# A change to a kernel

A Trainium2 kernel in raw Bass. Each change is traced through the code before it is run; then its result is given, and at the end why.

## The inputs

From the reference program:

~~~python
D_MODEL = 1024
BATCH = 1
SEQ = 512
DEPTH = 2
DEC_BATCH = 8
DEC_SEQ = 1
PAST_LEN = 2048
PAGE_SIZE = 128
N_MIXERS = 2
N_MLA_LAYERS = (DEPTH + 1) // 2
N_POOL_LAYERS = DEPTH // 2
EPS = 1e-6
N_HEADS = 8
QK_NOPE_DIM = 128
QK_ROPE_DIM = 64
V_HEAD_DIM = 128
Q_LORA_RANK = 384
KV_LORA_RANK = 256
CACHE_ROW = KV_LORA_RANK + QK_ROPE_DIM
ROPE_THETA = 10000.0
ATTN_SCALE = (QK_NOPE_DIM + QK_ROPE_DIM) ** -0.5
Q_BLOCK = 128
POOL_WINDOWS = (2, 4, 8, 16)
POOL_GROUPS = len(POOL_WINDOWS)
POOL_GROUP_DIM = D_MODEL // POOL_GROUPS
POOL_STATE_LEN = max(POOL_WINDOWS) - 1
PEER_HEADS = 8
PEER_N_KEYS = 128
PEER_N_EXPERTS = PEER_N_KEYS * PEER_N_KEYS
PEER_TOPK = 16
PEER_QUERY_DIM = 256
PEER_HALF = PEER_QUERY_DIM // 2
PEER_BLOCK = 128
PAGE_POOL_NUM = 5
PAGE_POOL_DEN = 4
kernel_name = 'hybrid_mla_pool_peer_adaln_step'
~~~

The reference program's inputs, by name, type and shape:

~~~text
x_prompt: float32 [1, 512, 1024]
x_sample: float32 [8, 1, 1024]
c_prompt: float32 [1, 1024]
c_sample: float32 [8, 1024]
cache_mla: float32 [1, 160, 128, 320]
state_pool: float32 [1, 8, 15, 1024]
page_table: int32 [8, 16]
norm_mix: float32 [2, 1024]
norm_ffn: float32 [2, 1024]
w_ada: float32 [2, 1024, 6144]
b_ada: float32 [2, 6144]
w_mla_in: float32 [1, 1024, 704]
g_q_lat: float32 [1, 384]
g_kv_lat: float32 [1, 256]
w_uq: float32 [1, 384, 1536]
w_uk: float32 [1, 256, 8, 128]
w_uv: float32 [1, 256, 8, 128]
g_qn_nope: float32 [1, 128]
g_qn_rope: float32 [1, 64]
g_kn_nope: float32 [1, 128]
g_kn_rope: float32 [1, 64]
w_mla_out: float32 [1, 1024, 1024]
w_pool: float32 [1, 4, 256, 256]
pool_scale: float32 [1, 1024]
w_peer_q: float32 [2, 1024, 2048]
peer_subkeys: float32 [2, 8, 2, 128, 128]
peer_u: float32 [2, 16384, 1024]
peer_v: float32 [2, 16384, 1024]
~~~

## The kernel

This version passes the check below. Parts that the changes do not touch are left out, as marked.

~~~python
from contextlib import ExitStack
import numpy as np
import concourse.bass as bass
from concourse import mybir
F32 = mybir.dt.float32
U32 = mybir.dt.uint32
I32 = mybir.dt.int32
ALU = mybir.AluOpType
ACT = mybir.ActivationFunctionType
AX_X = mybir.AxisListType.X
P = 128
D = 1024
# ... lines 13 to 17 left out
PAST = 2048
PAGE = 128
NPG = PAST // PAGE
DEPTH = 2
EPS = 1e-6
NH = 8
NOPE, ROPE, VD = 128, 64, 128
QH = NOPE + ROPE
QL, KL = 384, 256
QLC, KLC = QL // P, KL // P
ROW = KL + ROPE
ZW = QL + KL + ROPE
# ... lines 30 to 47 left out
UNIT = ADA // 4
UGRP = UNIT // 4
# ... lines 50 to 53 left out
def shape_constants():
    inv = (10000.0 ** (-np.arange(0, ROPE, 2) / ROPE)).astype(np.float32)
# ... lines 56 to 58 left out
    rot = np.zeros((P, NT + 1, 2, ROPE), np.float32)
# ... lines 60 to 79 left out
def decoder_step(nc, T, O):
    ctx = ExitStack()
    with ctx:
        def sb(name, shape, dt=F32):
            return ctx.enter_context(nc.sbuf_tensor(name, shape, dt))
        sems = {}
        def sem(name):
            if name not in sems:
                sems[name] = ctx.enter_context(nc.semaphore(name))
            return sems[name]
        ada_rows = nc.dram_tensor("ada_rows", (DEPTH, NC, ADA), F32, kind="Internal").ap()
        W = 12240
        x_tok = sb("x_tok", [P, NT + 1, D])
        big = sb("big", [P, 16384])
        ring = sb("ring", [P, 8, D])
        mod_mix = sb("mod_mix", [P, 3, D])
        mod_smp = sb("mod_smp", [P, 3, D])
        hT = sb("hT", [P, DC * P])
        hbuf = sb("hbuf", [P, 3, D])
        work = sb("work", [P, W])
        small = sb("small", [P, 2 * P + SROWS + NS + TOPK + HALF])
        tiny = sb("tiny", [P, 64])
        newton = sb("newton", [P, 48])
        ones = sb("ones", [P, P])
        ident = small[:, 0:P]
# ... lines 105 to 121 left out
        w_ukT = region(big, NH * KL, 16384).rearrange("p (h n) -> p h n", h=NH)
# ... lines 123 to 126 left out
        rows = region(work, (NT + 1) * ROW, W).rearrange("p (t n) -> p t n", t=NT + 1)
# ... lines 128 to 135 left out
        rot = sb("rot", [P, 2, ROPE])
        spare = mod_smp[:, :, :].rearrange("p m n -> p (m n)")
# ... lines 138 to 150 left out
        def mod_pieces(u, g):
            at, end, out = u * UNIT + g * UGRP, u * UNIT + (g + 1) * UGRP, []
            while at < end:
                k_ = at // D
                stop = min(end, (k_ + 1) * D)
# ... lines 156 to 159 left out
        rots = spare[:, rot_at:rot_at + NT * 2 * ROPE].rearrange("p (t a b) -> p t a b", t=NT, a=2)
        rot_of = lambda t: rots[:, t] if t < NT else rot[:, :, :]
        z_of = lambda t: z if t < NT else z_s
        h_of = lambda t: hbuf[:, 0, :] if t < NT else hbuf[:, 2, :]
        qs_of = lambda t: qs if t < NT else qs_s
        ks_of = lambda t: ks if t < NT else ks_s
        oT = hbuf[:, 2, :]
# ... lines 167 to 176 stand in the diff
        q_rot = keep[0:ROPE, 128:192]
        qnT_s = keep[:, 192:256]
        s_own = keep[0:1, 192:256]
        pos[0] = 0
        mod_ffn = region(work, 3 * D, W).rearrange("p (m n) -> p m n", m=3)
        h_keep = region(work, D, W)
        gain = h_keep
        diag = region(work, 2 * GRP * HALF, W).rearrange("p (b j n) -> p b j n", b=2, j=GRP)
        chosen = region(work, 2 * 2 * TOPK, W).rearrange("p (a k s) -> p a k s", a=2, k=2)
        work_slot = region(work, 2 * D, W)
        cached_all = region(work, 13 * ROW, W)
# ... lines 188 to 195 stand in the diff
        gate_s = region(work, TOPK // 2, W)
        vals = region(work, 2 * TOPK, W)
        idx = region(work, 2 * TOPK, W).bitcast(U32)
        idxf2 = [region(work, 2 * TOPK, W)]
# ... lines 200 to 211 left out
        kss = region(big, NPG * NH, 16384)
        krn = region(big, NPG * NH, 16384)
        krt = region(big, NPG * NH, 16384)
        sc_s = region(big, (NPG + 1) * NH, 16384).rearrange("p (g h) -> p g h", g=NPG + 1)
        ps_s = region(big, (NPG + 1) * NH, 16384).rearrange("p (g h) -> p g h", g=NPG + 1)
        ctx_s = region(big, KLC * NH * NS, 16384).rearrange("p (c h s) -> p c h s", c=KLC, h=NH)
        oT_s = region(big, NH * NS, 16384)
        pages = region(big, NS * NPG, 16384)[0:1].bitcast(I32)
# ... lines 220 to 246 left out
        hid_rep = mod_smp[:, 0:2, :]
# ... lines 248 to 252 left out
        pb = [ctx.enter_context(nc.psum_tensor(f"bank{i}", [P, 512], F32)) for i in range(8)]
# ... lines 254 to 294 left out
        page_turn, tail = {}, {}
        t_ = 2
        for r_ in range(NS):
            for g_ in range(NPG):
                while t_ in busy or t_ + 1 in busy:
                    t_ += 1
# ... lines 301 to 307 stand in the diff
        rank_turn = {ranks[k][0:2]: k for k in ranks if ranks[k][2] == 3}
        def pages_till(t):
            return sum(1 for k in page_turn if k < t)
        def scores_till(t):
            return sum(1 for q in range(NT) for h in range(PH) if head_turn(q, h) - 3 < t)
# ... lines 313 to 338 left out
        def _(sp):
            w = Turns(sp, "sp")
            def ld(dst, src, name):
                sp.dma_start(dst, src).then_inc(sem(name), 16)
            ld(small[:, :], T["small"], "consts_in")
            ld(hbuf[:, 0, 0:DC * NC].rearrange("p (c n) -> p c n", c=DC), T["cT"].rearrange("(c p) n -> p c n", p=P), "c_in")
            def mods(dst, l, first, who, n, norm, gain_=hT):
                for m, k in ((0, 1), (1, 0), (2, 2)):
                    cols = slice((first + k) * D, (first + k + 1) * D)
# ... lines 348 to 350 left out
            def sample_mods(l, first):
                for m, k in ((0, 1), (1, 0), (2, 2)):
                    ld(mod_smp[0:NS, m, :], ada_rows[l, 0:NS, (first + k) * D:(first + k + 1) * D], "smp_mods_in")
            def ada_slices(a, b):
                for n in range(a, b):
# ... lines 356 to 360 left out
                    if c < DC:
                        ld(ada_slot[n % ADA_SLOTS], T["w_ada"][l, c * P:(c + 1) * P, cols], f"ada_w_in{n % ADA_SLOTS}")
                    else:
                        ld(ada_slot[n % ADA_SLOTS][0:1, :], T["b_ada"][l:l + 1, cols], f"ada_w_in{n % ADA_SLOTS}")
# ... lines 365 to 367 left out
            mix_w = ((w_in, T["w_mla_in"][0]), (w_uq, T["w_uq"][0]), (w_uk, T["w_uk"][0].rearrange("c h d -> c (h d)")),
                     (w_uv, T["w_uv"][0].rearrange("c h d -> c (h d)")))
# ... lines 370 to 372 left out
            ld(x_tok[0:NS, NT, :], T["x_sample"].rearrange("b s d -> (b s) d"), "x_in0")
            ada_slices(ADA_SLOTS, NSLICE + 3)
            ld(x_tok[:, 0, :], T["x_prompt"][0, 0:P, :], "x_in0")
            sp.wait_ge(sem("c_act"), 1)
            ld(ks, T["norm_mix"][0].partition_broadcast(P), "x_in0")
# ... lines 378 to 383 left out
            for a, size in (("g_q_lat", QL), ("g_kv_lat", KL), ("g_kn_rope", ROPE), ("g_qn_nope", NOPE), ("g_qn_rope", ROPE), ("g_kn_nope", NOPE)):
                ld(gain_all[:, o:o + size], T[a][0].partition_broadcast(P), "gains_in")
                o += size
            ld(rot[:, :, :], T["rot"].rearrange("p (t a b) -> p t a b", t=NT + 1, a=2)[:, NT], "rot_in")
            ld(rots, T["rot"].rearrange("p (t a b) -> p t a b", t=NT + 1, a=2)[:, 0:NT], "rot_in")
# ... lines 389 to 393 left out
            for t in range(1, NT):
                ld(x_tok[:, t, :], T["x_prompt"][0, t * P:(t + 1) * P, :], "x_in")
# ... lines 396 to 398 left out
            ld(w_ukT, T["w_ukT"], "w_ukT_in")
            ada_slices(more + 3 * ADA_SLOTS, UNITS * NSLICE)
            for i, t in enumerate(mla_order):
                w.next("row_ready")
                n = tokens(t)
                if t < NT:
                    ld(O["rows_p"][0, 0, t * P:(t + 1) * P, :], rows[:, t, :], "rows_out")
                else:
                    ld(O["rows_s"].rearrange("l b s n -> (l b s) n"), rows[0:NS, NT, :], "rows_out")
                if i == 2:
                    w.next("own_ready")
                    ld(own_dram, tiny[0:NS, 40:48], "own_out")
# ... lines 411 to 413 left out
                    ld(w_out, T["w_mla_out"][0].rearrange("(c p) n -> p c n", p=P), "out_w_in")
                if i == NT:
                    sp.wait_ge(sem("hT_ps"), NT + 1)
                    for m, k in ((0, 1), (1, 0)):
                        ld(mod_first[:, m, :], ada_rows[0, NC - 1, (3 + k) * D:(4 + k) * D].partition_broadcast(P), "first_in")
            def load_head(l, i, h):
                ld(wk[i % 2], T["wk"][l, h], f"wk_in{i % 2}")
            sp.wait_ge(sem("z_ps"), NT + 1)
# ... lines 422 to 432 stand in the diff
            def sample_rows(l, first, norm):
                for m, k in ((0, 1), (1, 0), (2, 2)):
                    ld(mod_row[0:NS, m, :], ada_rows[l, 0:NS, (first + k) * D:(first + k + 1) * D], "smp_mods_in")
                ld(gain_row[0:NS, :], norm.partition_broadcast(NS), "smp_mods_in")
            def turn(t):
# ... lines 438 to 448 left out
                for n in (S0, S1):
                    for h in range(PH):
                        i = NT * PH + (n - S0) * PH + h
                        if t == smp_open[n] + 2 + 3 * h:
                            if h >= 2:
                                sp.wait_ge(sem("smp_sco_ps"), (n - S0) * PH + h - 1)
                            elif n == S0:
                                sp.wait_ge(sem("smp_out_ps"), 5)
                            else:
# ... lines 458 to 466 stand in the diff
                if t == -5:
                    sp.wait_ge(sem("x_mixed"), NT)
                    ld(pages, T["page_table"].rearrange("(a s) g -> a (s g)", a=1), "table_in")
                    mods(mod_ffn, 0, 3, "prompt", P, T["norm_ffn"][0], gain)
                    sp.wait_ge(sem("rows_out"), 16 * (NT + 1))
                    sp.wait_ge(sem("own_out"), 16)
# ... lines 473 to 479 stand in the diff
                    w.next("mods_set")
                    for m, k in ((0, 1), (1, 0)):
                        ld(mod_ffn[:, m, :], ada_rows[1, NC - 1, (3 + k) * D:(4 + k) * D].partition_broadcast(P), "mods_in")
                    ld(gain, T["norm_ffn"][1].partition_broadcast(P), "mods_in")
                if t == 70:
                    w.next("mods_set")
                for n in mix_at:
                    if t == mix_at[n] - 11:
# ... lines 488 to 490 left out
                        ld(hid[n % 4], T["norm_mix"][1].partition_broadcast(P), "mods_in")
                        sp.wait_ge(sem("sco_ps"), n // 2 * PH)
                        pooling_weights()
                    if t == mix_at[n] - 1:
                        sp.wait_ge(sem("choice_set"), n // 2 * 2 * PH)
                        ld(mod_pool[:, 2, :], ada_rows[1, NC - 1, 2 * D:3 * D].partition_broadcast(P), "pool_gain_in")
                        ld(gain_pool, T["pool_scale"][0].partition_broadcast(P), "pool_gain_in")
                    if t == mix_at[n] + 2:
                        w.next("mods_set")
                if t == out_turn - 2:
                    sp.wait_ge(sem("sco_ps"), NT * PH)
                    sp.wait_ge(sem("ctx_ps"), NS)
                    ld(w_uv_late, T["w_uv"][0].rearrange("(c p) h d -> p c (h d)", p=P), "smp_w_in0")
                    ld(mod_row[0:NS, 2, :], ada_rows[0, 0:NS, 2 * D:3 * D], "smp_gate_in")
                for i in range(4):
                    if t == out_turn - 2 + 2 * i:
                        if i:
                            sp.wait_ge(sem("smp_out_ps"), i)
                        ld(w_out_late[i], T["w_mla_out"][0, 2 * i * VD:2 * (i + 1) * VD].rearrange("(h p) n -> p h n", p=P), f"smp_w_in{(i + 1) % 2}")
# ... lines 510 to 512 left out
                if t == mix_at[6] + 4:
                    sp.wait_ge(sem("h_mix"), 4)
                    ld(O["pst_p"][0, 0], hid[3][P - STATE:P, :], "pst_out")
                if t == smp_open[S0] - 2:
                    sp.wait_ge(sem("smp_added"), 1)
                    sample_rows(0, 3, T["norm_ffn"][0])
                if t == opens[6] + 40:
                    sp.wait_ge(sem("smp_sco_ps"), PH)
                    pooling_weights()
                    ld(pool_gain_s[0:NS], T["pool_scale"][0].partition_broadcast(NS), "gain_s_in")
                    ld(state[0:NS * STATE], T["state_pool"].rearrange("l b r d -> (l b r) d"), "state_in")
                if t == opens[7] + 1:
                    sp.wait_ge(sem("x_routed"), 8)
                    sample_rows(1, 0, T["norm_mix"][1])
                if t == opens[7] + 4:
                    sp.wait_ge(sem("h_mix"), 5)
                    ld(O["pst_s"][0, :, STATE - 1, :], hid_s[0:NS, :], "pst_out")
                if t == opens[7] + 9:
                    sp.wait_ge(sem("x_pooled"), NT + 1)
                    sample_rows(1, 3, T["norm_ffn"][1])
                for n in (4, 5, 6, 7):
                    if t == opens[order[order.index(n) + 1]] + 1:
                        sp.wait_ge(sem("x_routed"), order.index(n) + 1)
                        ld(O["y_p"][0, (n - NT) * P:(n - NT + 1) * P, :], x_tok[:, n - NT, :], "y_out")
# ... lines 537 to 539 left out
            ld(O["y_s"].rearrange("b s d -> (b s) d"), x_tok[0:NS, NT, :], "y_out")
# ... lines 541 to 544 left out
        def _(pe):
            w = Turns(pe, "pe")
            mm = pe.matmul
# ... lines 548 to 551 left out
            def ada_slices(count):
                for _ in range(count):
# ... lines 554 to 562 left out
                    for g in range(4):
                        last = mm(ada_bank(u)[g * UROWS:(g + 1) * UROWS, 0:UGRP], cact[:, c, :] if c < DC else ones[0:1, 0:UROWS],
# ... lines 565 to 571 left out
            def spread_mods(u):
                pe.wait_ge(sem("ada_row"), u + 1)
                for j, (u_, g) in enumerate(spread_groups):
# ... lines 575 to 578 left out
                    mm(pb[2 + j % 3 * 2][:, 0:UGRP], ident[:, g * UROWS + NS:g * UROWS + NS + 1].to_broadcast([P, P]),
                       ada_stage[u], start=True, stop=True).then_inc(sem("bc_ps"), 1)
                    if j < SMP_GROUPS:
                        if j >= 3:
                            pe.wait_ge(sem("smp_dve"), j - 2)
                        mm(pb[3 + j % 3 * 2][0:NS, 0:UGRP], ident[:, g * UROWS:g * UROWS + NS],
# ... lines 585 to 590 left out
            def transpose_h(t, hb):
                n = tokens(t)
                w.next("h_ready")
                for c in range(DC):
                    k = c if n == NS else c % 4
                    last = pe.transpose(pb[4 + (c // 4 if n == P else 0)][:, k * n:k * n + n], hb[0:n, c * P:(c + 1) * P],
                                        ident[0:n, 0:n])
                last.then_inc(sem("hT_ps"), 1)
                ada_point()
            def latents(i):
# ... lines 601 to 612 left out
                for half in range(2):
                    if half:
                        ada_point()
                    for c in range(DC):
                        last = mm(pb[4 + half][0:n, 0:ZW // 2], hT[:, c * n:(c + 1) * n], w_in[:, c, half * ZW // 2:(half + 1) * ZW // 2],
                                  start=(c == 0), stop=(c == DC - 1))
                last.then_inc(sem("z_ps"), 1)
            def project(i):
# ... lines 621 to 632 left out
                for c in range(QLC):
                    pe.transpose(zq[:, c * n:(c + 1) * n], z_of(t)[0:n, c * P:(c + 1) * P], ident[0:n, 0:n])
                for c in range(KLC):
                    pe.transpose(zk[:, c * n:(c + 1) * n], rows[0:n, t, c * P:(c + 1) * P], ident[0:n, 0:n])
                pe.transpose(zk[0:ROPE, KLC * n:KLC * n + n], rows[0:n, t, KL:ROW], ident[0:n, 0:n])\
# ... lines 638 to 642 left out
                for b in range(3):
                    for c in range(QLC):
                        mm(pb[(2, 3, 6)[b]][0:n, :], cqT[:, c, 0:n], w_uq[:, c, b * 512:(b + 1) * 512], start=(c == 0), stop=(c == QLC - 1))
                ada_point()
                for b in range(2):
                    for c in range(KLC):
                        last = mm(pb[b][0:n, :], latT[:, c, 0:n], w_uk[:, c, b * 512:(b + 1) * 512], start=(c == 0), stop=(c == KLC - 1))
                last.then_inc(sem("qk_ps"), 1)
                if t < NT:
# ... lines 652 to 655 left out
                    for b, bank in enumerate(value_bank(t)):
                        for c in range(KLC):
                            last = mm(bank[:, :], latT[:, c, :], w_uv[:, c, b * 512:(b + 1) * 512], start=(c == 0), stop=(c == KLC - 1))
                    last.then_inc(sem("value_ps"), 1)
                ada_point()
            def turn_heads(i):
# ... lines 662 to 667 left out
                for h in range(NH):
                    pe.transpose(pb[(4 if i == 1 else 6) + h // 4][:, h % 4 * P:(h % 4 + 1) * P], q3[:, h, 0:NOPE], ident)
                    pe.transpose(pb[h // 4][0:ROPE, h % 4 * P:(h % 4 + 1) * P], q3[:, h, NOPE:QH], ident)
                    last = pe.transpose(pb[2 + h // 4][:, h % 4 * P:(h % 4 + 1) * P], ks[:, h * NOPE:(h + 1) * NOPE], ident)
                last.then_inc(sem("qkT_ps"), 1)
                ada_point()
            def sample_absorb():
# ... lines 675 to 679 left out
                for h in range(NH):
                    pe.transpose(pb[4][:, h * NS:(h + 1) * NS], q3[:, h, 0:NOPE], ident[0:n, 0:n])
                    last = pe.transpose(pb[5][0:ROPE, h * NS:(h + 1) * NS], q3[:, h, NOPE:QH], ident[0:n, 0:n])
# ... lines 683 to 685 left out
                for c in range(KLC):
                    for h in range(NH):
                        last = mm(pb[2][:, (c * NH + h) * NS:(c * NH + h + 1) * NS], w_ukT[:, h, c * P:(c + 1) * P],
# ... lines 689 to 691 left out
            def attend(t):
# ... lines 693 to 698 left out
                def scores(h):
                    bank = score_bank(h)
                    mm(bank[:, 0:keys], qnT[:, h * P:(h + 1) * P], knT[:, h, 0:keys], start=True, stop=False)
                    mm(bank[:, t * P:keys], ident, causal, start=False, stop=False)
                    mm(bank[:, 0:keys], qrT[0:ROPE, h * P:(h + 1) * P], krT[0:ROPE, 0:keys], start=False, stop=True)\
                        .then_inc(sem("s_ps"), 1)
                def probs_T(h):
                    w.next("p_norm")
                    for k in range(t + 1):
                        last = pe.transpose(pb[2 + h % 2 * 4][:, k * P:(k + 1) * P], probs[h % 3][:, k * P:(k + 1) * P], ident)
                    last.then_inc(sem("pT_ps"), 1)
                def head_out(h):
# ... lines 711 to 717 left out
                    for c in range(t + 1):
                        last = mm(pb[4 + h // 4][:, h % 4 * P:(h % 4 + 1) * P], values[c][:, h * VD:(h + 1) * VD],
# ... lines 720 to 728 left out
            def mix_out(t, b):
                if t == 0 and b == 0:
                    w.next("out_w_in", 16)
                for h in range(NH):
                    if h % 4 == 0 and b == 0:
                        pe.wait_ge(sem(f"o_ready{h // 4}"), t + 1)
                    last = mm(pb[4 + b][:, :], oT[:, h * P:(h + 1) * P], w_out[:, h, b * 512:(b + 1) * 512],
# ... lines 736 to 756 left out
            def turn_page(r, g):
                t = page_at[r, g] - 1
                no = r * NPG + g
                if g % PGRP == 0:
                    pe.wait_ge(sem(f"page_in{g // PGRP}"), 16 * PGRP * (r + 1))
# ... lines 762 to 774 stand in the diff
                       start=(c == 0), stop=(c == KLC - 1), skip_group_check=True)
                mm(pb[6][:, at + 8:at + 16], cachedT[0:ROPE, 2 * P:3 * P], q_rot[:, r * NH:(r + 1) * NH],
                   start=True, stop=True, skip_group_check=True)
                project_half(r, g, 0)
            def project_half(r, g, half):
                no = r * NPG + g
                if no:
                    pe.wait_ge(sem(f"k_squares{half}"), no)
                pe.wait_ge(sem("hT2_ready"), hiddens_till(page_at[r, g]))
                for c in range(KLC):
                    last = mm(pb[2 + half][:, :], cachedT[:, c * P:(c + 1) * P], w_uk[:, c, half * 512:(half + 1) * 512],
                              start=(c == 0), stop=(c == KLC - 1))
# ... lines 787 to 793 stand in the diff
            def context(r):
                pe.wait_ge(sem("p_sum"), r + 1)
# ... lines 796 to 806 stand in the diff
            def sample_heads():
                pe.wait_ge(sem("ctx_ready"), NS)
                pe.wait_ge(sem("smp_w_in0"), 16)
                for h in range(NH):
                    for c in range(KLC):
                        last = mm(pb[6][:, h * NS:(h + 1) * NS], w_uv_late[:, c, h * VD:(h + 1) * VD], ctx_s[:, c, h, :],
                                  start=(c == 0), stop=(c == KLC - 1))
                last.then_inc(sem("smp_out_ps"), 1)
            def sample_out(i):
                if i == 0:
                    pe.wait_ge(sem("smp_o_ready"), 1)
                    pe.wait_ge(sem("k_squares1"), NS * NPG)
                pe.wait_ge(sem(f"smp_w_in{(i + 1) % 2}"), 16 * (i // 2 + 1 + i % 2))
                for b in range(2):
                    for h in range(2):
                        last = mm(pb[2 + b][0:NS, :], oT_s[:, (2 * i + h) * NS:(2 * i + h + 1) * NS], w_out_late[i][:, h, b * 512:(b + 1) * 512],
                                  start=(i == 0 and h == 0), stop=(i == 3 and h == 1))
                last.then_inc(sem("smp_out_ps"), 1)
            def pool(n):
# ... lines 826 to 835 left out
                for c in range(DC):
                    ch = slice(c * P, (c + 1) * P)
                    if s:
                        out = pb[2][:, c * NS:(c + 1) * NS]
                        mm(out, state[0:NS * STATE, ch], bd[0:NS * STATE, 3, c // 2, 0:NS], start=True, stop=False)
                        last = mm(out, hb[0:NS, ch], bd[0:NS, 3, c // 2, NS:2 * NS], start=False, stop=True)
                    else:
                        out = pb[2 + c // 4][:, c % 4 * P:(c % 4 + 1) * P]
                        if n > 4:
                            mm(out, (h_keep if n == 6 else hid[(n - 1) % 4])[:, ch], bd[:, 2, c // 2, :], start=True, stop=False)
                        last = mm(out, hb[:, ch], bd[:, min(n - 4, 1), c // 2, :], start=(n == 4), stop=True)
                last.then_inc(sem("dT_ps"), 1)
            def pool_map(n):
# ... lines 849 to 852 left out
                for g in range(4):
                    for a in range(2):
                        c = 2 * g + a
                        last = mm(pb[g // 2][0:m, g % 2 * GD:(g % 2 + 1) * GD], dT[:, c * m:(c + 1) * m], w_pool[:, c, :],
                                  start=(a == 0), stop=(a == 1))
                last.then_inc(sem("map_ps"), 1)
                if n % 2:
                    w.mark(pe.transpose(pb[2][0:1, 0:1], ident[0:1, 0:1], ident[0:1, 0:1]), "mix_w_free")
            def hidden_T(n):
                m = outs_of(n)
                w.next("h_ready")
                if n < S0:
# ... lines 865 to 868 left out
                    for c in range(DC):
                        last = pe.transpose(pb[2 + c // 4][:, c % 4 * P:(c % 4 + 1) * P], hid[n % 4][:, c * P:(c + 1) * P], ident)
                else:
                    for c in range(DC):
                        last = pe.transpose(pb[2][:, c * NS:(c + 1) * NS], hid_s[0:NS, c * P:(c + 1) * P], ident[0:NS, 0:NS])
                last.then_inc(sem("hT2_ps"), 1)
            def queries(q, h, side):
                i = q * PH + h
                if side == 0:
# ... lines 878 to 880 left out
                    elif i:
                        pe.wait_ge(sem("qT_ready"), i)
                for c in range(DC):
                    last = mm(pb[0][:, side * 2 * P:(side + 1) * 2 * P], wk[i % 2][:, c * 2 * NK + side * NK:c * 2 * NK + (side + 1) * NK],
# ... lines 885 to 887 left out
            def key_scores(q, h):
# ... lines 889 to 894 left out
                for a in range(2):
                    for side in range(2):
                        last = mm(pb[1][:, (2 * a + side) * NK:(2 * a + side + 1) * NK], qT[:, side * 2 * P + a * P:side * 2 * P + (a + 1) * P],
                                  wk[i % 2][:, DC * 2 * NK + side * NK:DC * 2 * NK + (side + 1) * NK], start=True, stop=True, skip_group_check=True)
                last.then_inc(sem("sco_ps"), 1)
            def sample_queries(n, h):
# ... lines 901 to 904 left out
                for side in range(2):
                    for c in range(DC):
                        last = mm(pb[0][:, side * NS:(side + 1) * NS], wk[i % 2][:, c * 2 * NK + side * NK:c * 2 * NK + (side + 1) * NK],
                                  hTs[:, c * NS:(c + 1) * NS], start=(c == 0), stop=(c == DC - 1), skip_group_check=True)
                last.then_inc(sem("smp_q_ps"), 1)
            def sample_scores(n, h):
# ... lines 911 to 914 left out
                for side in range(2):
                    last = mm(pb[1 + 2 * side][0:SROWS, 0:NK], q_diag[:, (side * PH + h) * SROWS:(side * PH + h + 1) * SROWS],
                              wk[i % 2][:, DC * 2 * NK + side * NK:DC * 2 * NK + (side + 1) * NK], start=(h == 0), stop=(h == PH - 1))
                last.then_inc(sem("smp_sco_ps"), 1)
            def repeat_hidden(n):
# ... lines 920 to 922 left out
                for half in range(2):
                    for e in range(2):
                        last = mm(pb[2 + half][e * SROWS:(e + 1) * SROWS, :], sel[0:NS, :], hid_s[0:NS, half * 512:(half + 1) * 512],
                                  start=True, stop=True)
                last.then_inc(sem("rep_ps"), 1)
            def spread_hidden(n, g):
                if g:
                    pe.wait_ge(sem("spread_ready"), n + 1)
                elif n:
                    pe.wait_ge(sem("k_squares1"), pages_till(opens[n] - 2))
                for half in range(2):
                    for e in range(2):
                        last = mm(pb[2 + half][e * HALF:(e + 1) * HALF, :], ident[:, g * HALF:(g + 1) * HALF],
                                  hid[n % 4][:, half * 512:(half + 1) * 512], start=True, stop=True)
                last.then_inc(sem("spread_ps"), 1)
            def spread_choice(n, h):
# ... lines 939 to 943 left out
                for g in range(2 if n < S0 else 1):
                    for e in range(2):
                        last = mm(pb[1][e * HALF:(e + 1) * HALF, g * TOPK:(g + 1) * TOPK].rearrange("p (k s) -> p k s", k=2),
                                  ident[0:ranked_rows(n), g * HALF:(g + 1) * HALF], chosen[0:ranked_rows(n), n % 2, :, e * 8:(e + 1) * 8], start=True, stop=True)
                last.then_inc(sem("choice_ps"), 1)
            def background(t):
# ... lines 950 to 976 left out
                for r in range(NS):
                    if t == tail[r] + 1:
                        spread_max(r)
                    if t == tail[r] + 2:
                        spread_max2(r)
                    if t == tail[r] + 4:
                        context(r)
                    if t == tail[r] + 6:
# ... lines 985 to 1007 left out
            def expert_turn(t):
# ... lines 1009 to 1014 left out
                for half in range(2):
                    for j in range(GRP):
                        s = slot[(t * GRP + j) % SLOTS]
                        out = ybank(i)[half][j * HALF:(j + 1) * HALF, :] if n < S0 else ybank(i)[half][0:m, :]
                        last = mm(out, diag[:, t % 2, j, 0:min(m, HALF)], s[:, D + half * 512:D + (half + 1) * 512],
# ... lines 1020 to 1037 left out
        def _(act):
# ... lines 1039 to 1172 left out
            def copy_page(r, g):
                act.wait_ge(sem("page_ps"), r * NPG + g + 1)
                act.activation(cachedT[:, 0:256], pb[7][:, 0:256], ACT.Copy)
                act.activation(cachedT[0:ROPE, 256:384], pb[7][0:ROPE, 256:384], ACT.Copy).then_inc(sem("pageT"), 1)
            def square_page(r, g, half):
                act.wait_ge(sem(f"kk_ps{half}"), r * NPG + g + 1)
# ... lines 1179 to 1183 left out
            def exp_scores(r):
                act.wait_ge(sem("s_shift"), r + 1)
                act.activation(ps_s[:, :, :], sc_s[:, :, :], ACT.Exp).then_inc(sem("ps_ready"), 1)
# ... lines 1187 to 1351 left out
        def _(dve):
# ... lines 1353 to 1406 left out
            def heads_norm(i, part):
# ... lines 1408 to 1429 left out
                elif part == 3:
# ... lines 1431 to 1433 left out
                elif part == 4:
                    d(tt(q3[:, :, NOPE:QH], q3[:, :, NOPE:QH], heads(16, ROPE), ALU.mult))
                    d(tt(q3[:, :, NOPE:QH], q3[:, :, NOPE:QH], over_heads(gqr, ROPE), ALU.mult))
                    m = [sq[0:n, k * 512:(k + 1) * 512].rearrange("p (h d) -> p h d", h=NH) for k in range(2)]
                    for k in range(2):
                        d(tt(m[k], q3[:, :, NOPE:QH], rt[0:n, k, :].unsqueeze(1).to_broadcast([n, NH, ROPE]), ALU.mult))
# ... lines 1440 to 1442 left out
            def own_scores():
# ... lines 1444 to 1447 left out
                d(dve.tensor_reduce(tiny[0:n, 32:40], sq[0:n, 0:D].rearrange("p (h d) -> p h d", h=NH), AX_X, ALU.add))
                d(tt(sq[0:n, 0:512].rearrange("p (h d) -> p h d", h=NH), q3[:, :, NOPE:QH],
                     rows[0:n, NT, KL:ROW].unsqueeze(1).to_broadcast([n, NH, ROPE]), ALU.mult))
                d(dve.tensor_reduce(tiny[0:n, 40:48], sq[0:n, 0:512].rearrange("p (h d) -> p h d", h=NH), AX_X, ALU.add))
                d(tt(tiny[0:n, 40:48], tiny[0:n, 40:48], tiny[0:n, 32:40], ALU.add), "own_ready")
            def rank(n, h, part, between=lambda: None):
# ... lines 1454 to 1497 left out
                elif part == 1:
# ... lines 1499 to 1501 left out
                elif part == 2:
# ... lines 1503 to 1509 left out
                else:
# ... lines 1511 to 1516 left out
                    first = w.given["rank_step"]
# ... lines 1518 to 1520 left out
                    for k in sides:
                        need(first + 1 + k)
                        step(tt(hot[k], hot[k], idxf[0:m, k * TOPK:(k + 1) * TOPK].unsqueeze(1).to_broadcast([m, TOPK, TOPK]), ALU.mult))
                    for k in sides:
                        need(first + 3 + k)
                        step(dve.tensor_reduce(e_side[0:m, k * TOPK:(k + 1) * TOPK], hot[k], AX_X, ALU.add))
                    need(first + 5)
                    e(ts(e_side[0:m, 0:TOPK], e_side[0:m, 0:TOPK], float(NK), float(l * NK * NK), ALU.mult, ALU.add))
                    e_dst, g_dst = chosen[0:m, n % 2, 0, :], chosen[0:m, n % 2, 1, :]
                    need(first + 6)
# ... lines 1531 to 1534 left out
            def attend(t):
                keys = (t + 1) * P
                def row_max(h):
                    w.next("s_ps")
                    b = score_bank(h)
                    d(dve.tensor_reduce(tiny[:, 60:61], b[:, 0:keys], AX_X, ALU.max))
                    d(ts(tiny[:, 56 + h % 2:57 + h % 2], tiny[:, 60:61], -1.0, None, ALU.mult), "s_neg")
# ... lines 1542 to 1546 left out
                for h in range(NH):
                    w.next("p_ready")
                    d(dve.reciprocal(tiny[:, 61:62], tiny[:, 58 + h % 2:59 + h % 2]))
                    d(ts(probs[h % 3][:, 0:keys], probs[h % 3][:, 0:keys], tiny[:, 61:62], None, ALU.mult), "p_norm")
# ... lines 1551 to 1575 left out
            def sample_mod(j):
                u, g = spread_groups[j]
                dve.wait_ge(sem("smp_ps"), j + 1)
                for m, to, at, size in mod_pieces(u, g):
                    if m < 2:
                        last = dve.tensor_copy(mod_smp[0:NS, m, to:to + size], pb[3 + j % 3 * 2][0:NS, at:at + size])
# ... lines 1582 to 1588 left out
            d(stt(mod_smp[0:NS, 0, :], mod_smp[0:NS, 0, :], 1.0, ks[0:NS, :], ALU.add, ALU.mult), "smp_mods_set")
            norm_scale(x_tok[:, NT, :], h_of(NT), mod_smp, NS, 2)
# ... lines 1591 to 1597 left out
            d(stt(sq[:, 0:NOPE], ident, 1.0, gqn, ALU.mult, ALU.mult, accum_out=q_gain))
# ... lines 1599 to 1626 left out
            d(dve.memset(cached_own, 0.0), "smp_clear")
# ... lines 1628 to 1639 left out
            def final_scores(r):
                dve.wait_ge(sem("k_squares1"), r * NPG + NPG)
# ... lines 1642 to 1646 left out
                both = pb[6][:, 0:256].rearrange("p (g a h) -> p g a h", g=NPG, a=2)
                e(tt(sc_s[:, 0:NPG, :], both[:, :, 0, :], krn[:, :].rearrange("p (g h) -> p g h", g=NPG), ALU.mult))
                e(tt(sc_s[:, 0:NPG, :], sc_s[:, 0:NPG, :], both[:, :, 1, :], ALU.add))
                e(ts(sc_s[0:1, NPG, :], s_own[:, r * NH:(r + 1) * NH], 1.0, None, ALU.mult))
                e(dve.tensor_reduce(tiny[:, 8:8 + NH], sc_s[:, :, :].rearrange("p g h -> p h g"), AX_X, ALU.max), "s_max")
# ... lines 1652 to 1658 stand in the diff
                dve.wait_ge(sem("maxb_ps"), r + 1)
                tt(sc_s[:, :, :], sc_s[:, :, :], pb[6][:, P:P + NH].unsqueeze(1).to_broadcast([P, NPG + 1, NH]), ALU.subtract)\
                    .then_inc(sem("s_shift"), 1)
            def sums(r):
                dve.wait_ge(sem("ps_ready"), r + 1)
                dve.tensor_reduce(tiny[:, 24:24 + NH], ps_s[:, :, :].rearrange("p g h -> p h g"), AX_X, ALU.add).then_inc(sem("p_sum"), 1)
            def contexts(r):
                dve.wait_ge(sem("ctx_ps"), r + 1)
                dve.reciprocal(tiny[0:NH, 32:33], pb[6][0:NH, 144:145]).then_inc(sem("smp_tail"), 1)
                dve.wait_ge(sem("smp_tail"), r * 2 + 2)
                for c in range(KLC):
                    last = ts(ctx_n[c][0:NH, :], pb[6][0:NH, 160 + c * P:160 + (c + 1) * P], tiny[0:NH, 32:33], None, ALU.mult)
                last.then_inc(sem("ctx_norm"), 1)
            def keep_context(r):
                dve.wait_ge(sem("ctx_cols"), r + 1)
                ts(ctx_s[:, :, :, r:r + 1].rearrange("p c h s -> p c (h s)"), pb[6][:, 432:432 + 2 * NH].rearrange("p (c h) -> p c h", c=KLC),
                   1.0, None, ALU.mult).then_inc(sem("ctx_ready"), 1)
# ... lines 1676 to 1707 left out
            def background(t):
# ... lines 1709 to 1755 left out
                for r in range(NS):
                    if t == tail[r]:
                        final_scores(r)
                    if t == tail[r] + 1:
                        top(r)
                    if t == tail[r] + 2:
                        shift(r)
                    if t == tail[r] + 3:
                        sums(r)
                    if t == tail[r] + 5:
                        contexts(r)
                    if t == tail[r] + 6:
# ... lines 1768 to 1807 left out
_INS = ["x_prompt", "x_sample", "cache_mla", "state_pool", "page_table", "norm_mix", "norm_ffn", "w_ada", "b_ada", "w_mla_in",
        "g_q_lat", "g_kv_lat", "w_uq", "w_uk", "w_uv", "g_qn_nope", "g_qn_rope", "g_kn_nope", "g_kn_rope", "w_mla_out",
        "w_pool", "pool_scale"]
_OUTS = [("y_p", (1, SEQ, D)), ("y_s", (NS, 1, D)), ("rows_p", (1, 1, SEQ, ROW)), ("rows_s", (1, NS, 1, ROW)),
         ("pst_p", (1, 1, STATE, D)), ("pst_s", (1, NS, STATE, D))]
# ... lines 1813 to 1819 stand in the diff
    heads = np.asarray(inputs["w_peer_q"]).reshape(DEPTH, DC, P, PH, 2 * NK)
    heads = np.transpose(heads, (0, 3, 2, 1, 4)).reshape(DEPTH, PH, P, DC * 2 * NK)
    keys = np.transpose(inputs["peer_subkeys"], (0, 1, 4, 2, 3)).reshape(DEPTH, PH, PEER_HALF, 2 * NK)
    host["wk"] = np.ascontiguousarray(np.concatenate([heads, keys], axis=-1))
    host["uv"] = np.ascontiguousarray(np.concatenate([inputs["peer_u"], inputs["peer_v"]], axis=-1))
    host.update(shape_constants())
    arrays, T, O = {}, {}, {}
    for name, a in host.items():
        arrays["in_" + name] = a
        T[name] = nc.dram_tensor("in_" + name, a.shape, mybir.dt.from_np(a.dtype), kind="ExternalInput").ap()
    for name, shape in _OUTS:
        O[name] = nc.dram_tensor("out_" + name, shape, F32, kind="ExternalOutput").ap()
    decoder_step(nc, T, O)
    r = run_bass_kernel_spmd(nc, [arrays], core_ids=[0])
    return tuple(r.results[0]["out_" + name] for name, _ in _OUTS)
~~~

## The check

Each version is built for the chip and then run in the instruction-level simulator with its race detector on. The run must end, and the outputs must be finite and agree with the reference within bounds. A version can fail by a data race, a semaphore race, a deadlock, NaN or inf, wrong values, a read of memory that it has not written, or a refusal by the build. The simulator fills memory that was never written with NaN and refuses most reads of bytes that still belong to an earlier tile.

## Change 1, to the kernel above

~~~diff
--- before.py
+++ after.py
@@ -167,10 +167,11 @@
         latT_at = NH * SEQ + SEQ + (NT + 1) * ROW
         probs = [hT[:, 0:SEQ], hT[:, SEQ:2 * SEQ], work[:, latT_at:latT_at + SEQ]]
         score_bank = lambda h: pb[(0, 1, 3)[h % 3]]
-        PGRP = 4
+        PGRP, EARLY = 4, 9
         HEAD_PARTS, HEAD_STEP = (3, 3, 0), (2, 2, 1)
         q_gain = tiny[:, 50:51]
         keep = sb("keep", [P, 256])
+        pages_ahead = sb("pages_ahead", [P, 3 * D])
         own_dram = nc.dram_tensor("own_scores", (NS, NH), F32, kind="Internal").ap()
         cact = work[:, W - DC * UROWS - 80:W - 80].rearrange("p (c n) -> p c n", c=DC)
         q_abs = keep[:, 0:128].rearrange("p (c m) -> p c m", c=KLC)
@@ -188,8 +189,10 @@
         cached_own = region(work, KL, W)
         mod_row = cached_all[:, 0:3 * D].rearrange("p (m n) -> p m n", m=3)
         gain_row = cached_all[:, 3 * D:4 * D]
-        cached = [cached_all[:, g * ROW:(g + 1) * ROW] for g in range(13)]
-        cached += [mod_smp[:, 2, g * ROW:(g + 1) * ROW] for g in range(3)]
+        page_slots = [cached_all[:, g * ROW:(g + 1) * ROW] for g in range(13)]
+        page_slots += [mod_smp[:, 2, g * ROW:(g + 1) * ROW] for g in range(3)]
+        page_slots += [pages_ahead[:, g * ROW:(g + 1) * ROW] for g in range(EARLY)]
+        cached = lambda r, g: page_slots[(r * NPG + g) % len(page_slots)]
         expert = [region(work, KK, W).bitcast(U32) for _ in range(NT)]
         gate = [region(work, KK, W) for _ in range(NT)]
         expert_s = region(work, TOPK // 2, W).bitcast(U32)
@@ -301,7 +304,7 @@
                 page_turn[t_] = (r_, g_)
                 t_ += 2
             tail[r_] = t_
-            t_ += 7
+            t_ += 2
         out_turn = max(tail[NS - 1] + 7, head_turn(3, PH - 1) + 1)
         assert out_turn + 10 < smp_open[S0], out_turn
         page_at = {page_turn[k]: k for k in page_turn}
@@ -422,11 +425,12 @@
             ld(gain_first, T["norm_ffn"][0].partition_broadcast(P), "first_in")
             load_head(0, 0, 0)
             sp.wait_ge(sem("first_set"), 1)
-            def load_pages(r):
-                for g in range(NPG):
+            def load_pages(r, first, end):
+                for g in range(first, end):
                     page = sp.value_load(pages[0:1, r * NPG + g:r * NPG + g + 1], min_val=0, max_val=T["cache_mla"].shape[1] - 1)
-                    ld(cached[g], T["cache_mla"][0, bass.ds(page, 1)].rearrange("a p n -> (a p) n"), f"page_in{g // PGRP}")
-                ld(cached_own[0:1, :], O["rows_s"][0, r:r + 1, 0, 0:KL], f"page_in{NPG // PGRP}")
+                    ld(cached(r, g), T["cache_mla"][0, bass.ds(page, 1)].rearrange("a p n -> (a p) n"), f"page_in{g // PGRP}")
+                if end == NPG:
+                    ld(cached_own[0:1, :], O["rows_s"][0, r:r + 1, 0, 0:KL], f"page_in{NPG // PGRP}")
             def pooling_weights():
                 ld(band.rearrange("p (k n) -> p k n", k=16), T["band"].rearrange("p (k n) -> p k n", k=16), "pool_in")
                 ld(w_pool, T["w_pool"][0].rearrange("g (a p) n -> p (g a) n", p=P), "pool_in")
@@ -458,9 +462,14 @@
                                 sp.wait_ge(sem("mix_w_free"), 3)
                             load_head(layer_of(n), i, h)
                 for r in range(1, NS):
-                    if t == tail[r - 1] + 4:
+                    if t == tail[r - 1] - 8:
+                        if r >= 2:
+                            sp.wait_ge(sem("ctx_ps"), r - 1)
+                        sp.wait_ge(sem("page_ps"), (r - 1) * NPG + EARLY)
+                        load_pages(r, 0, EARLY)
+                    if t == tail[r - 1] + 5:
                         sp.wait_ge(sem("ctx_ps"), r)
-                        load_pages(r)
+                        load_pages(r, EARLY, NPG)
                 if t == AHEAD:
                     sp.wait_ge(sem("o_ps"), 2 * NT)
                     load_head(0, 1, 1)
@@ -473,7 +482,7 @@
                     ld(s_own, own_dram.rearrange("(a s) h -> a (s h)", a=1), "own_in")
                     w.next("smp_clear")
                     w.next("table_in", 16)
-                    load_pages(0)
+                    load_pages(0, 0, NPG)
                     ld(O["pst_s"][0, :, 0:STATE - 1, :], T["state_pool"][0, :, 1:STATE, :], "state_out")
                 if t == 47:
                     sp.wait_ge(sem("hT2_ps"), NT)
@@ -762,13 +771,21 @@
                 if no:
                     pe.wait_ge(sem("pageT"), no)
                 for c in range(KLC):
-                    pe.transpose(pb[7][:, c * P:(c + 1) * P], cached[g][:, c * P:(c + 1) * P], ident)
-                pe.transpose(pb[7][0:ROPE, 2 * P:3 * P], cached[g][:, KL:ROW], ident).then_inc(sem("page_ps"), 1)
+                    pe.transpose(pb[7][:, c * P:(c + 1) * P], cached(r, g)[:, c * P:(c + 1) * P], ident)
+                pe.transpose(pb[7][0:ROPE, 2 * P:3 * P], cached(r, g)[:, KL:ROW], ident).then_inc(sem("page_ps"), 1)
             def project_page(r, g):
                 no = r * NPG + g
                 pe.wait_ge(sem("pageT"), no + 1)
-                if g == 0 and r:
-                    pe.wait_ge(sem("ctx_ready"), r)
+                if r:
+                    gone = page_at[r, g] - tail[r - 1]
+                    if gone >= 7:
+                        pe.wait_ge(sem("ctx_ready"), r)
+                    elif gone >= 5:
+                        pe.wait_ge(sem("ctx_norm"), r)
+                    elif gone >= 3:
+                        pe.wait_ge(sem("s_shift"), r)
+                    else:
+                        pe.wait_ge(sem("max_diag"), r)
                 at = g * 16
                 for c in range(KLC):
                     mm(pb[6][:, at:at + 8], cachedT[:, c * P:(c + 1) * P], q_abs[:, c, r * NH:(r + 1) * NH],
@@ -787,7 +804,7 @@
                 last.then_inc(sem(f"kk_ps{half}"), 1)
             def spread_max(r):
                 pe.wait_ge(sem("s_max"), r + 1)
-                pe.transpose(pb[6][0:NH, 0:P], tiny[:, 8:8 + NH], ident).then_inc(sem("max_ps"), 1)
+                pe.transpose(pb[6][0:NH, 2 * P:3 * P], tiny[:, 8:8 + NH], ident).then_inc(sem("max_ps"), 1)
             def spread_max2(r):
                 pe.wait_ge(sem("max_diag"), r + 1)
                 mm(pb[6][:, P:P + NH], ones[0:NH, :], tiny[0:NH, 16:16 + NH], start=True, stop=True).then_inc(sem("maxb_ps"), 1)
@@ -796,11 +813,13 @@
                 mm(pb[6][0:NH, 144:145], tiny[:, 24:24 + NH], ones[:, 0:1], start=True, stop=True)
                 pe.wait_ge(sem(f"page_in{NPG // PGRP}"), 16 * (r + 1))
                 for g in range(NPG + 1):
-                    last = mm(pb[6][0:NH, 160:160 + KL], ps_s[:, g, :], cached[g][:, 0:KL] if g < NPG else cached_own, start=(g == 0), stop=(g == NPG))
+                    last = mm(pb[6][0:NH, 160:160 + KL], ps_s[:, g, :], cached(r, g)[:, 0:KL] if g < NPG else cached_own, start=(g == 0), stop=(g == NPG))
                 last.then_inc(sem("ctx_ps"), 1)
             def context_cols(r):
                 pe.wait_ge(sem("ctx_norm"), r + 1)
                 pe.sem_inc(sem("wait_done"), 1)
+                if r:
+                    pe.wait_ge(sem("ctx_ready"), r)
                 for c in range(KLC):
                     last = pe.transpose(pb[6][:, 432 + c * NH:432 + (c + 1) * NH], ctx_n[c][0:NH, :], ident[0:NH, 0:NH])
                 last.then_inc(sem("ctx_cols"), 1)
@@ -1652,7 +1671,7 @@
                 assert at[0] == LINKS
             def top(r):
                 dve.wait_ge(sem("max_ps"), r + 1)
-                dve.tensor_reduce(tiny[0:NH, 34:35], pb[6][0:NH, 0:P], AX_X, ALU.max).then_inc(sem("smp_tail"), 1)
+                dve.tensor_reduce(tiny[0:NH, 34:35], pb[6][0:NH, 2 * P:3 * P], AX_X, ALU.max).then_inc(sem("smp_tail"), 1)
                 dve.wait_ge(sem("smp_tail"), r * 2 + 1)
                 ts(tiny[0:NH, 16:24], ident[0:NH, 0:NH], tiny[0:NH, 34:35], None, ALU.mult).then_inc(sem("max_diag"), 1)
             def shift(r):
@@ -1813,7 +1832,7 @@
 def kernel(**inputs):
     import concourse.bacc as bacc
     from concourse.bass_utils import run_bass_kernel_spmd
-    nc = bacc.Bacc("TRN2", target_bir_lowering=False, num_devices=1)
+    nc = bacc.Bacc("TRN2", target_bir_lowering=False, num_devices=1, dynamic_dma_scratch_size=4096)
     host = {name: np.ascontiguousarray(inputs[name]) for name in _INS}
     host["cT"] = np.ascontiguousarray(np.concatenate([inputs["c_sample"], inputs["c_prompt"]], axis=0).T)
     host["w_ukT"] = np.ascontiguousarray(np.transpose(inputs["w_uk"][0], (2, 1, 0)))
~~~

### Trace

1. Hunks in order.
 - `EARLY = 9` and a new SBUF tensor `pages_ahead [P, 3*D]`.
 - `cached` becomes a function over 13+3+9 = 25 rotating slots.
 - The gap after each row's pages falls from 7 turns to 2.
 - `load_pages(r, first, end)` issues the own row only when `end == NPG`.
 - For r >= 1 the SP queue loads pages 0..8 at `tail[r-1] - 8` and pages 9..15 at `tail[r-1] + 5`. Row 0 loads whole.
 - `project_page` picks its wait by distance from the previous tail: `max_diag`, `s_shift`, `ctx_norm` or `ctx_ready`.
 - The max transpose and its reader move in bank 6 from columns 0:128 to 256:384.
 - `context` reads the new slots, and `context_cols` gains a wait on `ctx_ready`.
 - The builder gets `dynamic_dma_scratch_size=4096`.

2. Space, since the total is near the limit. Bytes per partition, with NT=4, DC=8, NS=8, SROWS=64, TOPK=16, HALF=64:
 - x_tok 20480, big 65536, ring 32768, mod_mix and mod_smp 24576, hT 4096, hbuf 12288, work 48960.
 - small 408*4 = 1632, tiny 256, newton 192, ones 512, rot 512, keep 1024.
 - The sum is 212832. The Trainium skill's SBUF page gives 224 KiB active less 16 KiB of descriptor scratch, or about 208 KiB.
 - The new tensor adds 12288, giving 225120. With 4096 bytes of scratch instead of 16 KiB the limit rises by the same 12288, so about as little remains as before, provided no left-out line allocates more.

3. Is a 4 KiB scratch enough for Pool's own DMAs? Page loads go through SP and use no SBUF ring. The Pool gathers are in left-out lines. A ring line of 4096 bytes holds 256 descriptors of 16 bytes, and a 128-row gather spread over 16 engines needs far fewer on each. The hang notes name too many descriptors for the carveout as a possible cause, so this stays a small open risk.

4. Do the slots collide? Row 0 has indices 0..15 in slots 0..15. Row 1 early has 16..24, exactly the nine in `pages_ahead` (9*320 = 2880 <= 3072). Row 1 late has 25..31, or slots 0..6, which held row 0 pages 0..6; their last reader is `context(0)`, and the late load waits `ctx_ps >= 1`. Row 2 early is 32..40, or slots 7..15, which held row 0 pages 7..15; the wait is `ctx_ps >= r - 1 = 1`. Row 7 early is 112..120, shared with indices 87..95, row 5 pages 7..15; the wait is `ctx_ps >= 6`, so `context(5)` is done. Late row 7, 121..127, reuses 96..102, row 6 pages 0..6; the wait is `ctx_ps >= 7`. Every reuse is ordered. PE matmuls complete in program order, so the transposes that read the slots earlier are covered too.

5. `cached_own` has one copy. It is rewritten only in the late load, after `ctx_ps >= r`, so `context(r-1)` has read it. Each row still gives `page_in4` one 16. Closed.

6. Can page semaphores be met by the wrong increments? `page_in0..3` reach 64 per row. The early load of row r sends four DMAs to group 0, four to group 1 and one to group 2. It first waits `page_ps >= (r - 1) * NPG + EARLY`. For r=1 that is 9, meaning page 8 of row 0 was transposed. Page 8 opens group 2, whose PE wait of 64 was therefore passed. All earlier increments of groups 0..2 have landed and their waits are behind. Had EARLY been 8 in that wait, group 2 would be exposed; nine closes it. Group 3 gets only late DMAs, after `ctx_ps >= r`. Closed for the middle and last rows by the same arithmetic.

7. Can the late load starve PE? Row r begins at tail+2 at the earliest, so page 8 is projected no sooner than tail+18 and its group is awaited at turn tail+17. SP issues pages 9..11 at tail+5 after PE's `context` at tail+4, and that context needs only the previous row. The early load needs page 8 of the previous row, at or before tail-16. No cycle appears.

8. Bank 6 columns. Scores take g*16, the maximum spread 128:136, the sum 144, the context 160:416, the columns 432:448. Pages 0, 1 and 2 of the next row, at tail+2, +4 and +6, touch only 0:48. Page 3 at tail+8 waits `ctx_ready`; if `busy` delays pages, distances grow and any page at 7 or more does so too. Page 8, on 128:144, is far past it. The `start=True` clears cover the whole bank, but each accumulation (two latent matmuls, seventeen context matmuls) is issued without another group between, so no partial sum loses its bits.

9. Bank conflict, PE write against DVE read. A different column does not help, by the Trainium skill's PSUM page; within one bank and quadrant only order does. Distance 2: `max_diag >= r` follows `final_scores` and `top`, the earlier bank 6 readers. `shift` reads after `maxb_ps`, which `spread_max2` gives in the same PE turn tail+2. If the page is projected before `spread_max2`, PE order plus `maxb_ps` puts `shift` after both. Distance 3 or 4: `s_shift` closes `shift`, and at 4 `contexts` waits for the later `context`. Distance 5 or 6: `ctx_norm` closes `contexts`, and at 6 `keep_context` waits for the later `context_cols`. Distance 7 upward: `ctx_ready`.

10. Step 9 needs the page calls of `background` to precede the tail loop. The call lines are left out, on both sides of the visible tail calls. The opposite order would expose distances 2, 4 and 6, but no printed line shows it, and all four thresholds fit page-first exactly.

11. Is `top` still right? Both writer and reader use `2 * P:3 * P`, partitions 0:8. The old context in those columns was read before `ctx_norm` of the previous row. Closed.

12. Does the next row overwrite scalars too early? `square_page(r+1,0)` needs `kk_ps0`, from `project_half` after `max_diag`, and that follows `final_scores` through `s_max`. So `kss` is read first. `sc_s`, `ps_s` and the tiny columns are rewritten about 32 turns later.

13. Deadlock over the new PE waits: project at tail+2 needs DVE tail+1; at tail+4, DVE tail+2; at tail+6, DVE tail+5, which needs PE tail+4; at tail+8, DVE tail+6, which needs PE tail+6. All point backwards. Distance 5 would need DVE's same turn, and whether it arises depends on `busy`, left out. The wait in `context_cols`, `ctx_ready >= r`, concerns the prior row, long done.

14. After the last row, `sample_heads` waits `ctx_ready >= NS`, and `mod_row` over the slots is first filled after `ctx_ps >= NS`. Reuse stays ordered.

15. No printed line gives a fault. The riskiest access is the next row's first score write to bank 6 during the tail, closed by `pe.wait_ge(sem("max_diag"), r)` with `maxb_ps` after it, given page-first order. What is left is that hidden call order (a bank race) and the smaller scratch. The forecast is a pass.

Verdict before the run: it passes the check (chance of passing: 79 in 100).

### Result

The version passed the check. It also gave the right result on a Trainium2 chip.

## Why change 1 passed

A near version failed with a semaphore race:

~~~text
SemaphoreRace: PE (I-7070) waits for semaphore $171 page_in1 >= 384, which can be met by SP (I-1516) (incremented it to 336), SP (I-1530) (incremented it to 352), SP (I-1544) (incremented it to 368), SP (I-1558) (incremented it to 384) and also by SP (I-1530) (incremented it to 352), SP (I-1544) (incremented it to 368), SP (I-1558) (incremented it to 384), SP (I-1747) (incremented it to 400): on hardware the wait may pass after either.
~~~

From that version to this one:

~~~diff
--- before.py
+++ after.py
@@ -466,4 +466,5 @@
                         if r >= 2:
                             sp.wait_ge(sem("ctx_ps"), r - 1)
+                        sp.wait_ge(sem("page_ps"), (r - 1) * NPG + EARLY)
                         load_pages(r, 0, EARLY)
                     if t == tail[r - 1] + 5:
~~~

Nine pages of the next row now load while the previous row is still being read, and both rows increment the same `page_in0..2`. That is where the change could most easily break.

In the near version, SP held the early load of row 6 only behind `ctx_ps >= 5`, which says nothing about row 5's page waits on groups 1 and 2. PE's `page_in1 >= 384` is row 5's group 1, since 16 * 4 * 6 = 384. Its own increments run 336, 352, 368, 384. SP (I-1747), to 400, is the fifth increment in the message and so likely row 6's page 4. The wait can be met by three of row 5's loads plus that one.

The added line makes SP wait for `page_ps >= 5 * 16 + 9 = 89`. Page 8 of row 5 is then transposed, so PE has passed row 5's waits on groups 0, 1 and 2, the only groups that `load_pages(r, 0, EARLY)` increments. Group 3 and `cached_own` stay behind `ctx_ps >= r`.

The deciding rule comes from the message and from the Trainium skill's DMA page: when two DMAs in flight share a semaphore, the later one's completions can fill the earlier one's count. Slot reuse is separate: the 25 slots are guarded by `ctx_ps`.

The trace in hindsight. The forecast was right. Step 6 decided it: it quotes `page_ps >= (r - 1) * NPG + EARLY`, shows that page 8 opens group 2, and closes groups 0 to 2 with that wait. The near version's message confirms this for `page_in1`. Step 10 rested on left-out lines for the page-first order in `background`, step 13 on the unseen `busy` for distance 5, step 3 on unseen Pool DMAs, and step 2 on no left-out line allocating more. The pass in the simulator and the right result on the chip show no fault from any of them in this version.

To carry over. When loads of the next round are issued early on semaphores shared with the current round, check that the issuing queue first waits for proof that, on every semaphore those loads increment, the consumer has passed its current wait or the increments which that wait counts have all landed; a wait that only frees the buffers does not give it.
